# A change to a kernel

A Trainium2 kernel in Tile. Each change is traced through the code before it is run; then its result is given, and at the end why.

## The inputs

From the reference program:

~~~python
D_MODEL = 1024
BATCH = 1
SEQ = 1024
DEPTH = 2
N_MIXERS = 2
N_A_LAYERS = (DEPTH + N_MIXERS - 1) // N_MIXERS
N_B_LAYERS = DEPTH // N_MIXERS
SSM_EXPAND = 2
D_INNER = SSM_EXPAND * D_MODEL
HEAD_DIM = 64
N_HEADS = D_INNER // HEAD_DIM
N_GROUPS = 4
HEADS_PER_GROUP = N_HEADS // N_GROUPS
D_STATE = 128
SSM_CONV = 4
CONV_DIM = D_INNER + 2 * N_GROUPS * D_STATE
D_IN_PROJ = 2 * D_INNER + 2 * N_GROUPS * D_STATE + N_HEADS
CHUNK = 128
DT_MIN = 0.001
DT_MAX = 0.1
CONV_KERNEL = 31
D_FF = -(-8 * D_MODEL // (3 * 256)) * 256
EPS = 1e-5
kernel_name = "hybrid_ssd_conformer_trunk"
_drawn_inputs = setup_inputs
def setup_inputs(seed: int = 0) -> dict:
    key = jax.random.key(seed)
    ks = iter(jax.random.split(key, 40))
    def nrm(shape, scale):
        return jax.random.normal(next(ks), shape, jnp.float32) * scale
    na, nb = N_A_LAYERS, N_B_LAYERS
    x = nrm((BATCH, SEQ, D_MODEL), 1.0)
    u = jax.random.uniform(next(ks), (na, N_HEADS), jnp.float32)
    dt0 = jnp.exp(u * (math.log(DT_MAX) - math.log(DT_MIN)) + math.log(DT_MIN))
    dt0 = jnp.maximum(dt0, 1e-4)
    ssm_dt_bias = dt0 + jnp.log(-jnp.expm1(-dt0))
    ssm_a_log = jnp.log(jax.random.uniform(next(ks), (na, N_HEADS), jnp.float32, 1.0, 16.0))
    return {
        "x": x,
        "ssm_norm": 1.0 + nrm((na, D_MODEL), 0.05),
        "ssm_w_in": nrm((na, D_MODEL, D_IN_PROJ), D_MODEL ** -0.5),
        "ssm_conv_w": nrm((na, SSM_CONV, CONV_DIM), SSM_CONV ** -0.5),
        "ssm_conv_b": nrm((na, CONV_DIM), 0.02),
        "ssm_dt_bias": ssm_dt_bias,
        "ssm_a_log": ssm_a_log,
        "ssm_d": 1.0 + nrm((na, N_HEADS), 0.1),
        "ssm_gate_norm": 1.0 + nrm((na, D_INNER), 0.05),
        "ssm_w_out": nrm((na, D_INNER, D_MODEL), D_INNER ** -0.5),
        "cv_norm": 1.0 + nrm((nb, D_MODEL), 0.05),
        "cv_w_pw1": nrm((nb, D_MODEL, 2 * D_MODEL), D_MODEL ** -0.5),
        "cv_b_pw1": nrm((nb, 2 * D_MODEL), 0.02),
        "cv_dw_w": nrm((nb, CONV_KERNEL, D_MODEL), CONV_KERNEL ** -0.5),
        "cv_dw_b": nrm((nb, D_MODEL), 0.02),
        "cv_ln_g": 1.0 + nrm((nb, D_MODEL), 0.05),
        "cv_ln_b": nrm((nb, D_MODEL), 0.02),
        "cv_w_pw2": nrm((nb, D_MODEL, D_MODEL), D_MODEL ** -0.5),
        "cv_b_pw2": nrm((nb, D_MODEL), 0.02),
        "ffn_norm": 1.0 + nrm((DEPTH, D_MODEL), 0.05),
        "ffn_w_gate": nrm((DEPTH, D_MODEL, D_FF), D_MODEL ** -0.5),
        "ffn_w_up": nrm((DEPTH, D_MODEL, D_FF), D_MODEL ** -0.5),
        "ffn_w_down": nrm((DEPTH, D_FF, D_MODEL), D_FF ** -0.5),
        "final_norm": 1.0 + nrm((D_MODEL,), 0.05),
    }
def setup_inputs(seed=0):
    import zlib
    import numpy as np
    out = dict(_drawn_inputs(seed))
    spreads = {}
    factors = {'cv_norm': 2.73, 'cv_b_pw1': 6.642, 'cv_dw_b': 11.923, 'cv_ln_b': 7.398, 'cv_b_pw2': 4.492}
    for name, (base, spread) in spreads.items():
        noise = np.random.default_rng([zlib.crc32(name.encode()), seed]).standard_normal(out[name].shape)
        drawn = base * np.exp(spread * noise) if base else spread * noise
        out[name] = __import__('jax').numpy.asarray(drawn.astype(out[name].dtype))
    for name, factor in factors.items():
        out[name] = (out[name] * factor).astype(out[name].dtype)
    return out
~~~

## The kernel

This version passes the check below. Parts that the changes do not touch are left out, as marked.

~~~python
from collections import deque
from contextlib import ExitStack
import concourse.bass as bass
import concourse.tile as tile
from concourse import mybir
from concourse.masks import make_identity
F32 = mybir.dt.float32
F32R = mybir.dt.float32r
AF = mybir.ActivationFunctionType
ALU = mybir.AluOpType
AX = mybir.AxisListType
PSUM = bass.MemoryType.PSUM
P = 128
L = 1024
D = 1024
T = 512
KD = D // P
NG = 4
NZ = T // P
DFF = 2816
NF = DFF // P
EPS = 1e-5
_PAR = [("ssm_norm", 8), ("conv_w", 96), ("conv_b", 24), ("gate", 16), ("dskip", 16),
        ("cv_norm", 8), ("b_pw1", 16), ("dw_w", 248), ("dw_b", 8), ("ln_g", 8), ("ln_b", 8),
        ("b_pw2", 8), ("ffn_norm", 16), ("final", 8), ("a_log", 32), ("dt_bias", 1)]
PAR_OFF = {}
# ... lines 27 to 30 left out
PAR_N = _o
NBIG = 17
NHALF = 3
NSMALL = 6
AHEAD = 1
BOOST = 60
NR = 2
HALO = 30
TW = HALO + T
HT = T // 2
MM = 0.2315
MH = 0.119
class Slots:
    def __init__(self, pool, prefix, n, shape):
        self.pool, self.prefix, self.shape = pool, prefix, shape
        self.free = deque(range(n))
        self.own = {}
        self.cnt = 0
    def new(self, name, dt=F32):
        assert self.free, [x[2] for x in self.own.values()]
        i = self.free.popleft()
        self.cnt += 1
        t = self.pool.tile(self.shape, dt, tag=f"{self.prefix}{i}", name=f"{name}_{self.prefix}{self.cnt}")
        self.own[id(t)] = (i, t, name)
        return t
    def drop(self, *ts):
        for t in ts:
            i = self.own.pop(id(t))[0]
            self.free.append(i)
class Unit:
    def __init__(self, run, load=None, t=0.0, pre=()):
        self.run, self.load, self.t, self.pre, self.then = run, load, t, pre, None
def weave(main, fill):
    out, n, m, j = [], len(main), len(fill), 0
    for i, f in enumerate(main):
        out.append(f)
        want = (i + 1) * m // n
        out += fill[j:want]
        j = want
    return out
def put(q, *at):
    out = []
    for i in range(len(q) + 1):
        for k, units in at:
            if (k if k >= 0 else len(q) + k) == i:
                out += units
        out += q[i:i + 1]
    return out
def at(units, places):
    return [(p, units[i:i + 1] if i < len(places) - 1 else units[i:]) for i, p in enumerate(places)]
class Trunk:
    def __init__(self, ctx, tc, io):
        self.tc, self.nc, self.io = tc, tc.nc, io
        self.cp = ctx.enter_context(tc.tile_pool(name="cp", bufs=1))
        self.wp = ctx.enter_context(tc.tile_pool(name="wp", bufs=1))
        self.ps = ctx.enter_context(tc.tile_pool(name="ps", bufs=1, space=PSUM))
        self.banks(mm=(0, 1, 2, 3), ss=(4, 5, 6, 7))
        self.big = Slots(self.cp, "b", NBIG, [P, 4, T])
        self.half = Slots(self.cp, "x", NHALF, [P, 4, HT])
        self.small = Slots(self.cp, "s", NSMALL, [P, T])
        self.n = 0
        self.weng = None
    def nm(self, s):
        self.n += 1
        return f"{s}_{self.n}"
    def banks(self, **use):
        self.use, self.turn = use, dict.fromkeys(use, 0)
    def bank(self, tag):
        if tag not in self.use:
            tag = "all" if "all" in self.use else "mm"
        i = self.use[tag][self.turn[tag] % len(self.use[tag])]
        self.turn[tag] += 1
        return self.ps.tile([P, T], F32, tag=f"p{i}", name=self.nm(f"p{i}"))
    def bank2(self):
        return self.bank("all")
    def consts(self):
        nc, cp = self.nc, self.cp
        self.c_sf, self.c_sr = self.big.new("sf"), self.big.new("sr", F32R)
        ff, fr = (x.rearrange("p a t -> p (a t)") for x in (self.c_sf, self.c_sr))
        self.le, self.cw, self.gh, self.ea = ff[:, :P], ff[:, P:P + 120], ff[:, 256:272], ff[:, 272:304]
        self.dtns = [ff[:, 304 + 128 * i:432 + 128 * i] for i in range(2)]
        self.dtk = ff[:, 560:944].rearrange("p (i c) -> p i c", c=128)
        self.raws = [ff[:, 944 + 516 * i:944 + 516 * i + T + 3] for i in range(2)]
        self.gtr, self.sel = fr[:, :P], fr[:, P:P + 512].rearrange("p (q c) -> p q c", c=64)
        self.er = fr[:, 640:1664].rearrange("p (i t) -> p i t", t=T)
        self.dtr = fr[:, 1664:1920].rearrange("p (i c) -> p i c", c=128)
        self.ndt = self.nraw = 0
        self.par = cp.tile([P, PAR_N], F32, name="par")
        nc.sync.dma_start(self.par, self.io["par"])
        self.ident = cp.tile([P, P], F32, name="ident")
        make_identity(nc, self.ident)
        tmp = self.small.new("fill")
        one, gt = tmp[:, :P], tmp[:, P:2 * P]
        nc.gpsimd.memset(one, 1.0)
        self.onesr = cp.tile([P, P], F32R, name="onesr")
        nc.vector.tensor_copy(self.onesr, one)
        self.ones = self.onesr.bitcast(F32)
        nc.gpsimd.affine_select(out=self.le, in_=one, pattern=[[1, P]], compare_op=ALU.is_ge,
                                fill=0.0, base=0, channel_multiplier=-1)
        nc.gpsimd.affine_select(out=gt, in_=one, pattern=[[-1, P]], compare_op=ALU.is_gt,
                                fill=0.0, base=0, channel_multiplier=1)
        nc.vector.tensor_copy(self.gtr, gt)
        self.small.drop(tmp)
    def selects(self):
        nc = self.nc
        tmp = self.small.new("selo")
        selo = tmp.rearrange("h (q c) -> h q c", c=64)
        nc.gpsimd.memset(selo, 1.0)
        for g in range(NG):
            s = selo[32 * g:32 * g + 8]
            nc.gpsimd.affine_select(out=s, in_=s, pattern=[[1, 8], [0, 64]], compare_op=ALU.is_equal,
                                    fill=0.0, base=0, channel_multiplier=-1)
        nc.vector.tensor_copy(self.sel, selo)
        self.small.drop(tmp)
    def halves(self):
        nc, cp = self.nc, self.cp
        o = PAR_OFF["conv_w"]
        nc.vector.tensor_scalar(self.cw, self.par[:, o:o + 120], 0.5, None, op0=ALU.mult)
        self.spare = cp.tile([P, 1], F32, name="spare")
        self.halo = cp.tile([P, 8, HALO], F32, name="halo")
        o = PAR_OFF["gate"]
        nc.vector.tensor_scalar(self.gh, self.par[:, o:o + 16], 0.5, None, op0=ALU.mult)
    def warm(self, n):
        acc = self.bank("mm")
        for _ in range(n):
            self.nc.tensor.matmul(acc[:, :P], self.ones, self.ones, start=True, stop=True)
    def pcol(self, name, i, n=1):
        o = PAR_OFF[name] + i
        return self.par[:, o:o + n]
    def split(self, hi, lo, src, eng=None):
        self.nc.scalar.activation(hi, src, AF.Copy)
        (eng or self.nc.vector).tensor_tensor(lo, src, hi.bitcast(F32), ALU.subtract)
    def weight(self, src, kk, cols=P, into=None):
        nc = self.nc
        st = self.wp.tile([P, 8, P], F32, tag="wst", bufs=2, name=self.nm("wst"))
        stv = st.rearrange("p k c -> p (k c)")[:, :kk * cols].rearrange("p (k c) -> p k c", c=cols)
        nc.sync.dma_start(stv, src)
        out = []
        for k0 in range(0, kk, 4):
            n = min(4, kk - k0)
            if into is None:
                hi = self.wp.tile([P, 4, P], F32R, tag="whi", bufs=4, name=self.nm("whi"))
                lo = self.wp.tile([P, 4, P], F32R, tag="wlo", bufs=4, name=self.nm("wlo"))
            else:
                hi, lo = (into[:, i + k0 // 4].rearrange("p (k c) -> p k c", c=P) for i in (0, 2))
            self.split(hi[:, :n, :cols], lo[:, :n, :cols], stv[:, k0:k0 + n], self.weng)
            out += [(hi[:, k, :cols], lo[:, k, :cols]) for k in range(n)]
        return out
    def gemm(self, acc, w, rhs):
        n, tot = 0, 3 * len(w)
        for (wh, wl), (xh, xl) in zip(w, rhs):
            for a, b in ((wl, xh), (wh, xl), (wh, xh)):
                self.nc.tensor.matmul(acc, a, b, start=n == 0, stop=n == tot - 1)
                n += 1
    def sq_add(self, key, x, pool=False, add=None):
        nc = self.nc
        w = x.shape[-1]
        def square(to):
            if pool:
                nc.gpsimd.tensor_tensor(to, x, x, ALU.mult)
            else:
                nc.scalar.activation(to, x, AF.Square)
        if key not in self.sums:
            self.sums[key] = self.small.new("ssum")
            square(self.sums[key][:, :w])
            return
        s = self.sums[key][:, :w]
        q = self.small.new("sq")
        square(q[:, :w])
        (add or nc.vector).tensor_tensor(s, s, q[:, :w], ALU.add)
        self.small.drop(q)
    def sqrt_table(self, s):
        self.nc.scalar.activation(self.spare, s[:, :1], AF.Sqrt)
    def rstd_a(self, key, n, tag="ss", nz=NZ):
        nc = self.nc
        s = self.sums.pop(key)
        st = self.bank(tag)
        for z in range(nz):
            nc.tensor.matmul(st[:, z:z + 1], s[:, z * P:(z + 1) * P], self.ones[:, :1], start=True, stop=True)
        self.small.drop(s)
        w = self.cp.tile([P, 16], F32, tag="stat", bufs=3, name=self.nm("stat"))
# ... lines 212 to 218 left out
        rh = self.cp.tile([P, NZ], F32R, tag="rh", bufs=3, name=self.nm("rh"))[:, :nz]
        nc.vector.tensor_copy(rh, r)
        nc.vector.tensor_tensor(t, r, rh.bitcast(F32), ALU.subtract)
        dg = self.small.new("dgh", F32R), self.small.new("dgl", F32R)
        id4 = self.ident.unsqueeze(1).to_broadcast([P, nz, P])
# ... lines 224 to 226 left out
        return dg
    def rstd_b(self, dg, tag="ss", nz=NZ):
        bc = self.bank(tag)[:, :nz * P]
        for k, d in enumerate(dg):
            self.nc.tensor.matmul(bc, self.onesr, d[:, :nz * P], start=k == 0, stop=k == 1)
        self.small.drop(*dg)
        return bc
    def hv(self, b):
        return [self.h[b][d // 4][:, d % 4] for d in range(KD)]
    def norm_u(self, b, gname, g0=0, keep=None, pool=(), whole=False):
        nc = self.nc
        st = {}
        def first():
            st["dg"] = self.rstd_a(("h", b), D)
        def second(d0):
            if d0 == 0:
                st["bc"] = self.rstd_b(st["dg"])
                if keep is not None:
                    nc.scalar.activation(keep, st["bc"], AF.Copy)
                if b in self.UB:
                    self.big.drop(*self.UB.pop(b))
                self.U[b], self.UB[b] = [], []
                if whole:
                    self.RU[b] = [self.big.new("ru"), self.big.new("ru")]
            bigs = self.UB[b]
            for d in range(d0, d0 + 2):
                if d % 4 == 0:
                    bigs += [self.big.new("uhi", F32R), self.big.new("ulo", F32R)]
                hi, lo = bigs[-2][:, d % 4], bigs[-1][:, d % 4]
                t = self.RU[b][d // 4][:, d % 4] if whole else self.small.new("un")
                nc.vector.scalar_tensor_tensor(t, self.hv(b)[d], self.pcol(gname, g0 + d), st["bc"],
                                               op0=ALU.mult, op1=ALU.mult)
                self.split(hi, lo, t, nc.gpsimd if d in pool else None)
                if not whole:
                    self.small.drop(t)
                self.U[b].append((hi, lo))
        return [Unit(first)] + [Unit(lambda d=d: second(d)) for d in range(0, KD, 2)]
# ... lines 264 to 276 left out
    def drop_u(self, b):
        return Unit(lambda: self.big.drop(*self.UB.pop(b)))
    def load_x(self, b):
        for q in range(2):
            t = self.cp.tile([P, 4, T], F32, name=f"h{b}{q}")
            self.h[b].append(t)
            for j in range(4):
                self.nc.sync.dma_start(t[:, j], self.io["xT"][4 * q + j, :, b * T:(b + 1) * T])
    def x_sums(self, b):
        for x in self.hv(b):
            self.sq_add(("h", b), x, True, self.nc.gpsimd)
    def mixer_setup(self):
        nc = self.nc
# ... lines 290 to 297 left out
        self.EM = [self.c_em[:, 0], self.c_em[:, 1], self.c_ms[:, 3]]
        self.EB = self.c_em[:, 2:4].rearrange("p a (j z l) -> p (a j) z l", z=2, l=P)
        self.XDT = [self.c_xd[:, 0], self.c_xd[:, 1]]
        self.XDD = [self.c_xd[:, 2], self.c_xd[:, 3]]
        self.CBM, self.BTOK, self.HT = (self.c_ms[:, i] for i in range(3))
        self.nE = self.nA = 0
        self.carry = self.cp.tile([P, 24, 3], F32, name="carry")
        self.XS, self.SZ, self.YN = {}, {}, {}
    def dt_path(self, b, u=None, fac=None):
        st = {}
        def load():
            st["w"] = self.weight(self.io["w_dt"], 8, 32)
        def gemm():
            st["acc"] = self.bank("mm")
            self.gemm(st["acc"][:32], st["w"], self.U[b] if u is None else u)
        return [Unit(gemm, load), Unit(lambda: self.dt_pre(b, st["acc"], fac)), Unit(lambda: self.dt_post(b))]
    def dt_pre(self, b, acc, fac):
# ... lines 315 to 321 left out
        tp = self.bank("ss")
        for z in range(NZ):
            nc.tensor.transpose(tp[:, z * 32:(z + 1) * 32], raw[:32, z * P:(z + 1) * P], self.ident[:32, :32])
        self.small.drop(raw)
        dt = self.dtn = self.dtns[self.ndt % 2]
        self.ndt += 1
        sa, sb = self.small.new("dta"), self.small.new("dtb")
        v, m, e, t = (sa[:, 128 * i:128 * i + 128] for i in range(4))
        t2, p = (sb[:, 128 * i:128 * i + 128] for i in range(2))
        ts, tt, stt = nc.vector.tensor_scalar, nc.vector.tensor_tensor, nc.vector.scalar_tensor_tensor
        nc.vector.tensor_copy(v, tp[:, :128])
        ts(m, v, 0.0, None, op0=ALU.max)
        stt(e, m, -2.0, v, op0=ALU.mult, op1=ALU.add)
        nc.scalar.activation(e, e, AF.Exp)
        ts(t, e, 2.0, None, op0=ALU.add)
        nc.vector.reciprocal(t, t)
        tt(t, t, e, ALU.mult)
        tt(t2, t, t, ALU.mult)
        ts(p, t2, 1.0 / 15, None, op0=ALU.mult)
        for c in (13, 11, 9, 7, 5, 3):
            stt(p, p, 1.0 / c, t2, op0=ALU.add, op1=ALU.mult)
        stt(p, p, 1.0, t, op0=ALU.add, op1=ALU.mult)
        stt(dt, p, 2.0, m, op0=ALU.mult, op1=ALU.add)
        self.small.drop(sa, sb)
    def dt_post(self, b):
        nc, dt = self.nc, self.dtn
        tt, stt = nc.vector.tensor_tensor, nc.vector.scalar_tensor_tensor
        k, ar, ea = self.dtk, self.dtr, self.ea
        a, dd, et = (k[:, i] for i in range(3))
        nc.scalar.activation(ea, self.pcol("a_log", 0, 32), AF.Exp)
        stt(a.rearrange("p (z h) -> p z h", h=32), dt.rearrange("p (z h) -> p z h", h=32), -1.0,
            ea.unsqueeze(1).to_broadcast([P, NZ, 32]), op0=ALU.mult, op1=ALU.mult)
        nc.scalar.activation(ar[:, 0], a, AF.Copy)
        tt(ar[:, 1], a, ar[:, 0].bitcast(F32), ALU.subtract)
        q = self.bank("ss")
        nc.tensor.matmul(q[:, :128], self.gtr.bitcast(F32), a, start=True, stop=True)
        nc.tensor.matmul(q[:, 128:256], self.ones, a, start=True, stop=True)
        nc.scalar.activation(dd, q[:, :128], AF.Exp)
        tt(dd, dd, dt, ALU.mult)
        nc.scalar.activation(et, q[:, 128:256], AF.Exp)
        z3 = lambda x: x.rearrange("p (z h) -> p z h", h=32)
        self.dt, self.dd, self.et = z3(dt), z3(dd), z3(et)
        ap = self.small.new("apad")
        apz = ap.rearrange("p (z g h) -> p z g h", z=NZ, h=32)
        nc.gpsimd.memset(ap, 0.0)
        nc.gpsimd.tensor_copy(apz[:, :, :, :8], a.rearrange("p (z g h) -> p z g h", z=NZ, h=8))
        ac = self.bank("ss")
        for z in range(NZ):
            nc.tensor.matmul(ac[:, z * P:(z + 1) * P], ap[:, z * P:(z + 1) * P], self.le, start=True, stop=True)
        self.small.drop(ap)
        e = self.small.new("eacs")
        nc.scalar.activation(e, ac, AF.Exp)
        self.split(self.er[:, 0], self.er[:, 1], e)
        self.small.drop(e)
        self.ah, self.al = z3(ar[:, 0].bitcast(F32)), z3(ar[:, 1].bitcast(F32))
    def conv4(self, b, c, acc, dst, fac=None):
        nc = self.nc
        raw = self.raws[self.nraw % 2]
        self.nraw += 1
        if b == 0:
            nc.gpsimd.memset(raw[:, :3], 0.0)
        else:
            nc.gpsimd.tensor_copy(raw[:, :3], self.carry[:, c])
        if fac is None:
            nc.scalar.activation(raw[:, 3:], acc, AF.Copy)
        else:
            nc.vector.tensor_tensor(raw[:, 3:], acc, fac, ALU.mult)
        if b == 0:
            nc.gpsimd.tensor_copy(self.carry[:, c], raw[:, T:])
        v = self.small.new("v")
        w = lambda k: self.cw[:, 4 * c + k:4 * c + k + 1]
        nc.scalar.activation(v, raw[:, 3:], AF.Identity, scale=w(3), bias=self.cw[:, 96 + c:97 + c])
        for k in (2, 1, 0):
            nc.vector.scalar_tensor_tensor(v, raw[:, k:k + T], w(k), v, op0=ALU.mult, op1=ALU.add)
        nc.scalar.activation(dst, v, AF.Tanh)
        nc.vector.scalar_tensor_tensor(dst, dst, 1.0, v, op0=ALU.add, op1=ALU.mult)
        self.small.drop(v)
    def in_proj(self, i, u=None, fac=None):
        b, g = divmod(i, NG)
        par = i % 2
        W = {}
        def load(n):
            W[n] = self.weight(self.io["w_in"][10 * g + n], 8)
        def gemm(n):
            W["acc", n] = self.bank("mm")
            self.gemm(W["acc", n], W.pop(n), self.U[b] if u is None or n >= NR else u)
        def run(n):
            if ("acc", n) not in W:
# ... lines 410 to 413 left out
            elif n < 6:
                if n == 2:
                    self.XS[i] = self.big.new("xs")
                self.conv4(b, 4 * g + n - 2, acc, self.XS[i][:, n - 2], fac if n < NR else None)
            else:
                if n == 6:
                    self.SZ[i] = self.big.new("sz")
                s = self.SZ[i][:, n - 6]
                self.nc.scalar.activation(s, acc, AF.Tanh, scale=0.5)
                self.nc.vector.scalar_tensor_tensor(s, s, 1.0, acc, op0=ALU.add, op1=ALU.mult)
        units = [Unit(lambda n=n: run(n), lambda n=n: load(n)) for n in range(10)]
        if u is not None:
            return [Unit(lambda n=n: gemm(n), lambda n=n: load(n)) for n in range(NR)], [
                Unit(lambda n=n: run(n)) for n in range(NR)] + units[NR:]
        return units
    def ssd(self, i):
        nc = self.nc
        b, g = divmod(i, NG)
        par = i % 2
        BT, CT = self.c_bc[:, par], self.c_bc[:, 2 + par]
        H = self.c_H[:, g]
        zs = lambda z: slice(z * P, (z + 1) * P)
        hs = slice(8 * g, 8 * g + 8)
        st = {}
        tt = nc.vector.tensor_tensor
        r4 = lambda x: x.rearrange("p (j l) -> p j l", l=P)
        r8 = lambda x: x.rearrange("p (h q) -> p h q", q=64)
        head = lambda x, z: x[:, z, hs].unsqueeze(2).to_broadcast([P, 8, 64])
        first = lambda z: b == 0 and z == 0
        last = lambda z: b == 1 and z == NZ - 1
        def prep():
            cb = self.bank("ss")
            for z in range(NZ):
                nc.tensor.matmul(cb[:, zs(z)], BT[:, zs(z)], CT[:, zs(z)], start=True, stop=True)
            tt(r4(self.CBM), r4(cb), self.le.unsqueeze(1).to_broadcast([P, NZ, P]), ALU.mult)
            bt = self.bank("ss")
            for z in range(NZ):
                nc.tensor.transpose(bt[:, zs(z)], BT[:, zs(z)], self.ident)
            nc.scalar.activation(self.BTOK, bt, AF.Copy)
        def A(z):
            for q in range(2):
                amh, aml = self.c_am[:, self.nA % 2], self.c_am[:, 2 + self.nA % 2]
                self.nA += 1
                h4 = slice(8 * g + 4 * q, 8 * g + 4 * q + 4)
                lb = self.le.unsqueeze(1).to_broadcast([P, 4, P])
                nc.gpsimd.tensor_tensor(r4(amh), lb, self.ah[:, z, h4].unsqueeze(2).to_broadcast([P, 4, P]), ALU.mult)
                for k in range(4):
                    h = 8 * g + 4 * q + k
                    nc.scalar.activation(aml[:, zs(k)], self.le, AF.Copy, scale=self.al[:, z, h:h + 1])
                st["am", z, q] = (amh, aml)
            xt = self.bank("ss")
            for j in range(4):
                nc.tensor.transpose(xt[:, zs(j)], self.XS[i][:, j, zs(z)], self.ident)
            tt(r8(self.XDT[z % 2]), r8(xt), head(self.dt, z), ALU.mult)
            if not last(z):
                tt(r8(self.XDD[z % 2]), r8(xt), head(self.dd, z), ALU.mult)
        def B(z):
            for q in range(2):
                amh, aml = st.pop(("am", z, q))
                sg = self.bank("ss")
                nc.tensor.matmul(sg, self.gtr, aml, start=True, stop=False)
                nc.tensor.matmul(sg, self.gtr, amh, start=False, stop=True)
                E = self.EM[self.nE % 3]
                self.nE += 1
                nc.scalar.activation(E, sg, AF.Exp)
                tt(r4(E), r4(E), self.CBM[:, zs(z)].unsqueeze(1).to_broadcast([P, 4, P]), ALU.mult)
                st["m", z, q] = E
        def decay(z):
            w = slice(z * P, (z + 2) * P)
            for a in range(2):
                eb = self.bank("ss")
                for j in range(2):
                    gp = slice(32 * g, 32 * g + 8)
                    lt = self.sel.rearrange("p q c -> p (q c)")[gp, zs(2 * a + j)]
                    o = eb[:, 2 * P * j:2 * P * (j + 1)]
                    nc.tensor.matmul(o, lt, self.er[gp, 1, w], start=True, stop=False)
                    nc.tensor.matmul(o, lt, self.er[gp, 0, w], start=False, stop=True)
                nc.scalar.activation(self.c_em[:, 2 + a], eb, AF.Copy)
        def C(z):
            XS, SZ = self.XS[i], self.SZ[i]
            EB = self.EB[:, :, z % 2]
            if not first(z):
                O = self.bank("ss")
                for j in range(4):
                    nc.tensor.matmul(O[:, zs(j)], H[:, zs(j)], CT[:, zs(z)], start=True, stop=True)
                tt(EB, EB, r4(O), ALU.mult)
            Y = self.bank("ss")
            for q in range(2):
                E = st.pop(("m", z, q))
                for r in range(4):
                    hh = 4 * q + r
                    po = 64 * (hh % 2)
                    nc.tensor.matmul(Y[po:po + 64, zs(hh // 2)], self.XDT[z % 2][:, hh * 64:(hh + 1) * 64],
                                     E[:, zs(r)], start=True, stop=True)
            if not last(z):
                S = self.bank("ss")
                nc.tensor.matmul(S, self.BTOK[:, zs(z)], self.XDD[z % 2], start=True, stop=True)
                if first(z):
                    nc.scalar.activation(H, S, AF.Copy)
                else:
                    nc.gpsimd.tensor_tensor(r8(self.HT), r8(H), head(self.et, z), ALU.mult)
                    tt(H, self.HT, S, ALU.add)
            if not first(z):
                tt(EB, EB, r4(Y), ALU.add)
            for j in range(4):
                src = Y[:, zs(j)] if first(z) else EB[:, j]
                nc.vector.scalar_tensor_tensor(EB[:, j], XS[:, j, zs(z)], self.pcol("dskip", 4 * g + j), src,
                                               op0=ALU.mult, op1=ALU.add)
            tt(SZ[:, :, zs(z)], SZ[:, :, zs(z)], EB, ALU.mult)
            if z == 0:
                self.sums["g", i] = self.small.new("gsum")
            sq = self.small.new("gsq")
            nc.scalar.activation(r4(sq), SZ[:, :, zs(z)], AF.Square, scale=0.5)
            nc.vector.tensor_reduce(self.sums["g", i][:, zs(z)], sq.rearrange("p (j l) -> p l j", l=P),
                                    axis=AX.X, op=ALU.add)
            self.small.drop(sq)
        def t1():
            self.big.drop(self.XS.pop(i))
            st["dg"] = self.rstd_a(("g", i), 512)
        def t2():
            SZ = self.SZ.pop(i)
            bc = self.rstd_b(st["dg"])
            yh, yl = self.big.new("yh", F32R), self.big.new("yl", F32R)
            for j in range(4):
                nc.vector.scalar_tensor_tensor(SZ[:, j], SZ[:, j], self.gh[:, 4 * g + j:4 * g + j + 1], bc,
                                               op0=ALU.mult, op1=ALU.mult)
                self.split(yh[:, j], yl[:, j], SZ[:, j])
            self.big.drop(SZ)
            self.YN[i] = (yh, yl)
        steps = [prep, lambda: A(0), lambda: (B(0), decay(0)), lambda: A(1)]
        for z in range(NZ):
            steps.append(lambda z=z: (C(z), decay(2)) if z == 1 else C(z))
            if z + 1 < NZ:
                steps.append(lambda z=z: B(z + 1))
            if z + 2 < NZ:
                steps.append(lambda z=z: A(z + 2))
        return [Unit(f) for f in steps + [t1, t2]]
    def w_out(self, i):
        b, g = divmod(i, NG)
        W = {}
        def load(d):
            W[d] = self.weight(self.io["w_out"][8 * g + d], 4)
        def run(d):
            yh, yl = self.YN[i]
            acc = self.bank("mm")
            self.gemm(acc, W.pop(d), [(yh[:, j], yl[:, j]) for j in range(4)])
            h = self.hv(b)[d]
            self.nc.vector.tensor_tensor(h, h, acc, ALU.add)
            if g == NG - 1:
                self.sq_add(("h", b), h)
            if d == KD - 1:
                self.big.drop(yh, yl)
        return [Unit(lambda d=d: run(d), lambda d=d: load(d)) for d in range(KD)]
    def sums_u(self, b):
        nc = self.nc
        tt, stt = nc.vector.tensor_tensor, nc.vector.scalar_tensor_tensor
        lo, hi = slice(HT, T), slice(0, HT)
        f32 = lambda x: x.bitcast(F32)
        def join(q):
            if q == 0:
                self.RU[b] = [self.big.new("ru"), self.big.new("ru")]
            h, l = self.UB[b][2 * q:2 * q + 2]
            for j in (slice(0, 2), slice(2, 4)):
                tt(self.RU[b][q][:, j], f32(h[:, j]), f32(l[:, j]), ALU.add)
        def keep(name, x):
            t = self.big.new("tu", F32R)
            v = t.rearrange("p a (x y) -> p (a x) y", y=HT)
            self.split(v[:, :4], v[:, 4:], x)
            self.TU[b][name] = [(v[:, k], v[:, 4 + k]) for k in range(4)]
            self.TB[b].append(t)
        def first():
            r0, r1 = self.RU[b]
            self.TU[b], self.TB[b] = {}, []
            tt(r0[:, :, lo], r0[:, :, lo], r0[:, :, hi], ALU.subtract)
            tt(r0[:, :, hi], r0[:, :, hi], r1[:, :, hi], ALU.subtract)
            stt(r1[:, :, hi], r0[:, :, lo], -1.0, r1[:, :, hi], op0=ALU.mult, op1=ALU.subtract)
            keep("t2", r1[:, :, hi])
        def second():
            r0, r1 = self.RU[b]
            keep("n3", r0[:, :, hi])
            tt(r1[:, :, lo], r1[:, :, lo], r1[:, :, hi], ALU.add)
            keep("t4", r1[:, :, lo])
            self.big.drop(r1)
        def last():
            r0, (uh, ul) = self.RU.pop(b)[0], self.UB[b][:2]
            self.split(uh[:, :, hi], ul[:, :, hi], r0[:, :, lo])
            self.big.drop(r0)
            for name, k0, c in (("b11", 0, lo), ("t1", 0, hi), ("b21", 4, lo), ("b22", 4, hi)):
                self.TU[b][name] = [(h[:, c], l[:, c]) for h, l in self.U[b][k0:k0 + 4]]
        return [Unit(lambda q=q: join(q)) for q in range(2) if b not in self.whole] + [
            Unit(first), Unit(second), Unit(last)]
    def seven(self, b, src, done):
        nc = self.nc
        W, A = {}, {}
        tt, add, sub = nc.vector.tensor_tensor, ALU.add, ALU.subtract
        def fetch():
            W["q"] = self.big.new("wq")
            nc.sync.dma_start(W["q"], src.rearrange("p a k c -> p a (k c)"))
        def sums():
            q, s = W["q"], self.big.new("ws")
            W["s"] = s
            tt(s[:, 1:3], q[:, 0:4:3], q[:, 2:3].to_broadcast([P, 2, T]), add)
            tt(s[:, 0], q[:, 0], s[:, 2], add)
            tt(s[:, 3], q[:, 1], s[:, 0], add)
        def pair(n0, n1, x, last):
            w = self.big.new("wh", F32R)
            self.split(w[:, 0:2], w[:, 2:4], x)
            for i, n in enumerate((n0, n1)):
                W[n] = [tuple(w[:, i + o, k * P:(k + 1) * P] for o in (0, 2)) for k in range(4)]
            W["big", last] = w
        def wa():
            pair("a11", "a12", W["q"][:, 0:2], "a12")
        def wb():
            pair("s2", "s3", W["s"][:, 0:2], "s3")
            hi = self.wp.tile([P, 4, P], F32R, tag="whi", bufs=4, name=self.nm("whi"))
            lo = self.wp.tile([P, 4, P], F32R, tag="wlo", bufs=4, name=self.nm("wlo"))
            flat = lambda x: x.rearrange("p k c -> p (k c)")
            self.split(flat(hi), flat(lo), W["q"][:, 3])
            W["a22"] = [(hi[:, k], lo[:, k]) for k in range(4)]
            self.big.drop(W.pop("q"))
        def wc():
            pair("s1", "s4", W["s"][:, 2:4], "s4")
            self.big.drop(W.pop("s"))
        def product(wn, un, to, more=False):
            n = 0
            for (wh, wl), (xh, xl) in zip(W.pop(wn), self.TU[b][un]):
                for x, y in ((wl, xh), (wh, xl), (wh, xh)):
                    nc.tensor.matmul(to, x, y, start=n == 0 and not more, stop=n == 11, skip_group_check=True)
                    n += 1
            if ("big", wn) in W:
                self.big.drop(W.pop(("big", wn)))
        def p1():
            a, c = self.bank("gs"), self.bank("gs")
            A["a"], A["e"], A["c"] = a[:, :HT], c[:, :HT], c[:, HT:]
            product("a11", "b11", A["a"])
            A["s"] = self.small.new("vw")
            A["v"], A["u"] = A["s"][:, :HT], A["s"][:, HT:]
            nc.scalar.activation(A["v"], A["a"], AF.Copy)
        def p2():
            product("a12", "b21", A["e"])
            A["x"] = self.half.new("hx")
            tt(A["x"][:, 1], A["v"], A["e"], add)
        def p6():
            product("s2", "t2", A["a"], True)
            nc.scalar.activation(A["u"], A["a"], AF.Copy)
        def p7():
            product("s3", "n3", A["c"])
        def p5():
            product("s1", "t1", A["a"], True)
            nc.scalar.activation(A["v"], A["a"], AF.Copy)
            tt(A["x"][:, 2], A["c"], A["v"], sub)
        def p3():
            product("s4", "b22", A["a"], True)
            done(A["a"], (A["x"],))
        def p4():
            product("a22", "t4", A["c"], True)
            tt(A["x"][:, 3], A["c"], A["u"], sub)
            self.small.drop(A.pop("s"))
            done(None, (A["x"],))
        t = 12 * MH
        return {1: Unit(p1, t=t, pre=((12, fetch), (4.5, wa))), 2: Unit(p2, t=t),
                6: Unit(p6, t=t, pre=((9, sums), (4.5, wb))), 7: Unit(p7, t=t),
                5: Unit(p5, t=t, pre=((4.5, wc),)), 3: Unit(p3, t=t), 4: Unit(p4, t=t)}
    def ffn(self, l, f0, nf, blocks, done=(), halves=False, fast=False):
        nc = self.nc
        hid, W = {b: [] for b in blocks}, {}
        def hl(b, f):
            t = hid[b][f // 2]
            return t[:, f % 2], t[:, 2 + f % 2]
        def load_gu(f, s):
            p, m = divmod(f0 + f, 2)
            W[f, s] = self.weight(self.io["w_gu"][l, p, s, :, 2 * m:2 * m + 2].rearrange("p a k c -> p (a k) c"), 8)
# ... lines 686 to 700 left out
        def gate(f, quarter, rest):
            x = W["x", f] = rest[0]
            if quarter is not None:
                nc.scalar.activation(x[:, 0], quarter, AF.Silu)
            else:
                nc.scalar.activation(x[:, 1:], x[:, 1:], AF.Silu)
        def up(f, quarter, rest):
            b, y = blocks[0], rest[0]
            x = W["x", f]
            if quarter is not None:
                nc.vector.tensor_tensor(x[:, 0], x[:, 0], quarter, ALU.mult)
                return
            nc.vector.tensor_tensor(x[:, 1:], x[:, 1:], y[:, 1:], ALU.mult)
            t = self.big.new("hid", F32R)
            hid[b].append(t)
            self.split(t[:, 0:2], t[:, 2:4], x.rearrange("p (m n) c -> p m (n c)", n=2))
            self.half.drop(W.pop(("x", f)), y)
        def load_dn(d):
            keep = self.big.new("wdn", F32R) if halves else None
            W["d", d] = self.weight(self.io["w_dn"][l, d, :, f0:f0 + nf], nf, into=keep)
        def dn(d, c, part):
            w = W["d", d]
            if d == 1 and done:
# ... lines 724 to 742 left out
    def chain(self, *parts):
        out = list(parts[0][0])
        for (_, dn), nxt in zip(parts, parts[1:] + (None,)):
            out += nxt[0][:2] + dn + nxt[0][2:] if nxt else dn
        return out
    def chain7(self, *parts, free, hold, lag=4, gap=2):
        first, parts = (parts[:1], parts[1:]) if not isinstance(parts[0][0][0], dict) else ((), parts)
# ... lines 750 to 780 left out
    def cin(self, j):
        return self.ci[j // 3].rearrange("p a t -> p (a t)")[:, j % 3 * TW:(j % 3 + 1) * TW]
    def pw1(self, b):
        nc = self.nc
        W = {}
        def load(j, s):
            W[j, s] = self.weight(self.io["w_pw1"][j, :, s], 8)
# ... lines 788 to 833 left out
    def cnorm(self, b):
# ... lines 835 to 837 left out
        def total():
            s = st["s"] = self.small.new("msum")
            c = cs()
            nc.vector.tensor_tensor(s, c[0], c[1], ALU.add)
            for x in c[2:]:
                nc.vector.tensor_tensor(s, s, x, ALU.add)
        def center(j0):
            if j0 == 0:
                st["mu"] = self.bank2()
                nc.tensor.matmul(st["mu"], self.ones, st["s"], start=True, stop=True)
                self.small.drop(st["s"])
            for c in cs()[j0:j0 + 4]:
                nc.vector.scalar_tensor_tensor(c, st["mu"], -1.0 / D, c, op0=ALU.mult, op1=ALU.add)
                self.sq_add(("c", b), c)
        def first():
            st["dg"] = self.rstd_a(("c", b), D)
        def second(j0):
# ... lines 855 to 858 left out
            for j in range(j0, j0 + 2):
# ... lines 860 to 862 left out
                nc.vector.tensor_tensor(c, c, st["bc"], ALU.mult)
                nc.scalar.activation(c, c, AF.Silu, scale=self.pcol("ln_g", j), bias=self.pcol("ln_b", j))
                hi, lo = bigs[-2][:, j % 4], bigs[-1][:, j % 4]
                self.split(hi, lo, c)
                self.LU[b].append((hi, lo))
                if j % 4 == 3:
                    self.big.drop(self.co[b][j // 4])
        return ([Unit(total)] + [Unit(lambda j=j: center(j)) for j in (0, 4)] + [Unit(first)]
                + [Unit(lambda j=j: second(j)) for j in range(0, 8, 2)])
    def pw2(self, b):
        nc = self.nc
        W = {}
        def load(d):
            W[d] = self.weight(self.io["w_pw2"][d], 8)
        def run(d):
            acc = self.bank2()
            self.gemm(acc, W.pop(d), self.LU[b])
            h = self.hv(b)[d]
            nc.vector.scalar_tensor_tensor(h, acc, self.pcol("b_pw2", d), h, op0=ALU.add, op1=ALU.add)
            self.sq_add(("h", b), h)
            if d == KD - 1:
                self.big.drop(*self.LB[b])
        return [Unit(lambda d=d: run(d), lambda d=d: load(d), 24 * MM) for d in range(KD)]
    def final(self, b, part=()):
        nc = self.nc
        st = {}
        n = T // 2 if part else T
        t0 = part[0] if part else 0
        def first():
            st["dg"] = self.rstd_a(("h", b) + part, D, nz=n // P)
        def second():
            bc = self.rstd_b(st["dg"], nz=n // P)
            for d in range(KD):
                h = self.hv(b)[d][:, t0:t0 + n]
                nc.vector.scalar_tensor_tensor(h, h, self.pcol("final", d), bc, op0=ALU.mult, op1=ALU.mult)
                nc.sync.dma_start(self.io["yT"][d, :, b * T + t0:b * T + t0 + n], h)
        return [Unit(first), Unit(second)]
    def run(self):
        nc = self.nc
        self.h = {0: [], 1: []}
        self.U, self.UB, self.TU, self.TB, self.RU, self.sums, self.LU, self.LB = ({} for _ in range(8))
        self.whole = set()
        self.ci, self.co = [], {0: [], 1: []}
        call = lambda f, *a: Unit(lambda: f(*a))
        self.consts()
        self.mixer_setup()
        fac = self.small.new("fac")
        raw = []
        dt = self.dt_path(0, raw, fac)
        early, ip = self.in_proj(0, raw, fac)
        dt[0].load()
        self.load_x(0)
        self.warm(10)
        early[0].load()
        u, rb = self.raw_u(0, "ssm_norm")
        self.halves()
        raw += u
        nu = self.norm_u(0, "ssm_norm", 0, fac, (0, 1, 3, 5, 7))
        dt[0].load = early[0].load = None
        q = dt[:1] + nu + early + [call(lambda: self.big.drop(*rb))] + dt[1:] + [call(self.selects)] + ip[:NR]
        q += [call(lambda: self.small.drop(fac))] + ip[NR:]
        q += [call(self.load_x, 1)]
        for i in range(8):
            wo = self.w_out(i - 1) if i else []
            post = []
            if i == 3:
                dtp = self.dt_path(1)
                ip = self.in_proj(4)
                n1 = self.norm_u(1, "ssm_norm")
                fill = [self.drop_u(0)] + put(wo, *at(n1, (0, 2, 3, 4, 6))) + dtp[:1] + ip[:1] + dtp[1:2] + ip[1:]
                post = dtp[2:]
            elif i < 7:
                ip = self.in_proj(i + 1)
                fill = ([call(self.x_sums, 1)] if i == 2 else []) + ip[:3] + wo + ip[3:]
            else:
                ag, ad = self.ffn(0, 18, 4, [0])
                fill = [self.drop_u(1)] + put(wo, *at(self.norm_u(0, "ffn_norm"), (2, 4, 5, 6, 8))) + ag[:6]
            q += weave(self.ssd(i), fill) + post
        q += [Unit(lambda: self.big.drop(*self.mix_bigs)), call(self.phase, 8)]
        fast = lambda *a, **k: self.ffn(*a, fast=True, **k)
        su = self.sums_u(0)
        q += ag[6:] + put(weave(self.w_out(7), ad), *at(su, (1, 3, 5, 8, 16)))
        n1 = self.norm_u(1, "ffn_norm")
        c = self.chain7(fast(0, 0, 6, [0]), fast(0, 6, 6, [0]), fast(0, 12, 4, [0]), fast(0, 16, 2, [0], [0]), free=0, hold=5)
        q += [call(self.phase7)] + put(c, *at(n1, (-11, -9, -7, -5, -3))) + [call(self.phase, 8)]
        n0 = self.norm_u(0, "cv_norm")
        p1, cv = self.pw1(0), self.conv31(0, 1000)
        c = self.chain(self.ffn(0, 8, 7, [1]), self.ffn(0, 15, 7, [1]))
        q += put(c[:2], *at(n0, (0, 1))) + [call(self.phase, 6, nc.gpsimd)]
        for j in range(8):
            q += p1[2 * j:2 * j + 2] + (cv[j:j + 1] if j < 4 else [])
        ln, p2 = self.cnorm(0), self.pw2(0)
        q += cv[4:] + put(c[2:], *at(ln, (-10, -9, -8, -6, -4, -3, -2, -1)))
        q += [call(self.phase, 8)]
        q += put(p2, *at(self.sums_u(1), (2, 3, 4, 5, 6)))
        n0 = self.norm_u(0, "ffn_norm", 8)
        c = self.chain7(fast(0, 0, 6, [1]), fast(0, 6, 2, [1], [1]), free=1, hold=6)
        q += [call(self.phase7)] + put(c, *at(n0, (-13, -11, -9, -7, -5))) + [call(self.phase, 8)]
        n1 = self.norm_u(1, "cv_norm")
        p1, cv = self.pw1(1), self.conv31(1, 1200)
        c = self.chain(self.ffn(1, 0, 7, [0]), self.ffn(1, 7, 7, [0]))
        q += put(c[:2], *at(n1, (0, 1))) + [call(self.phase, 6, nc.gpsimd)]
        for j in range(8):
            q += p1[2 * j:2 * j + 2] + (cv[j:j + 1] if j < 4 else [])
        ln, p2 = self.cnorm(1), self.pw2(1)
        q += cv[4:] + put(c[2:], *at(ln, (-10, -9, -8, -6, -4, -3, -2, -1)))
        q += [call(self.phase, 8)]
        self.whole = {1}
        q += put(p2, *at(self.sums_u(0), (2, 3, 4, 5, 6)))
        n1 = self.norm_u(1, "ffn_norm", 8, whole=True)
        c = self.chain7(fast(1, 14, 6, [0]), fast(1, 20, 2, [0], [0]), free=0, hold=5)
        q += [call(self.phase7)] + put(c, *at(n1, (-13, -11, -9, -7, -5)))
        f0, f1, f2 = self.final(0), self.final(1, (0,)), self.final(1, (HT,))
        c = self.chain7(self.ffn(1, 0, 2, [1]), fast(1, 2, 6, [1]), fast(1, 8, 6, [1]), fast(1, 14, 4, [1]),
                        fast(1, 18, 4, [1], [1], True), free=1, hold=4)
        q += put(c, *at(self.sums_u(1), (1, 2, 4)), (2, f0[:1]), (3, f0[1:]), (-7, f1[:1]), (-5, f1[1:])) + f2
        self.emit(q)
    def phase7(self):
        self.banks(gs=(0, 1, 2, 3), ss=(4,), all=(5, 6, 7))
        self.weng = None
    def phase(self, n, weng=None):
        self.banks(all=tuple(range(n)), cv=tuple(range(n, 8)))
        self.weng = weng
    def emit(self, q):
        loads = [k for k, u in enumerate(q) if u.load]
        done = 0
        begin, early = 0.0, []
        for k, u in enumerate(q):
            early += [(begin - lead, fn) for lead, fn in u.pre]
            u.begin = begin
            begin += u.t
        early.sort(key=lambda x: x[0])
        def ahead(fn):
            keep = self.tc.cur_priority
            self.tc.cur_priority = keep - BOOST
            fn()
            self.tc.cur_priority = keep + (self.tc.cur_priority - keep + BOOST)
        for k, u in enumerate(q):
            while early and early[0][0] <= u.begin + 1e-6:
                ahead(early.pop(0)[1])
            while done < len(loads) and (loads[done] <= k or (sum(1 for x in loads[:done] if x >= k) < 1 + AHEAD
# ... lines 1004 to 1009 left out
def build(nc, tc, io):
    with ExitStack() as ctx:
        Trunk(ctx, tc, io).run()
def layout(inputs):
# ... lines 1014 to 1016 left out
    def tiles(w, k):
        return w.reshape(k, P, -1, P).transpose(2, 1, 0, 3)
    pieces = {
# ... lines 1020 to 1034 left out
        "dt_bias": np.tile(f["ssm_dt_bias"][0], 4).reshape(P, 1),
# ... lines 1036 to 1054 left out
def kernel(**inputs):
# ... lines 1056 to 1060 left out
    for name, a in arrays.items():
        io[name] = nc.dram_tensor(name, a.shape, mybir.dt.from_np(a.dtype), kind="ExternalInput").ap()
    io["yT"] = nc.dram_tensor("yT", (KD, P, L), F32, kind="ExternalOutput").ap()
# ... lines 1064 to 1068 left out
~~~

## The check

Each version is built for the chip and then run in the instruction-level simulator with its race detector on. The run must end, and the outputs must be finite and agree with the reference within bounds. A version can fail by a data race, a semaphore race, a deadlock, NaN or inf, wrong values, a read of memory that it has not written, or a refusal by the build. The simulator fills memory that was never written with NaN and refuses most reads of bytes that still belong to an earlier tile. Tile gives a tile its slot at its first write; tiles of one tag take their slots in the order in which the code first writes them, while other ready work may be reordered; a deadlock over slots is found when the kernel is built.

## Change 1, to the kernel above

~~~diff
--- before.py
+++ after.py
@@ -112,8 +112,9 @@
         self.dtk = ff[:, 560:944].rearrange("p (i c) -> p i c", c=128)
         self.raws = [ff[:, 944 + 516 * i:944 + 516 * i + T + 3] for i in range(2)]
         self.gtr, self.sel = fr[:, :P], fr[:, P:P + 512].rearrange("p (q c) -> p q c", c=64)
-        self.er = fr[:, 640:1664].rearrange("p (i t) -> p i t", t=T)
-        self.dtr = fr[:, 1664:1920].rearrange("p (i c) -> p i c", c=128)
+        self.er = fr[:, 640:1152]
+        self.dtr = fr[:, 1152:1408].rearrange("p (i c) -> p i c", c=128)
+        self.part = ff[:, 1976:1978]
         self.ndt = self.nraw = 0
         self.par = cp.tile([P, PAR_N], F32, name="par")
         nc.sync.dma_start(self.par, self.io["par"])
@@ -133,15 +134,21 @@
         self.small.drop(tmp)
     def selects(self):
         nc = self.nc
-        tmp = self.small.new("selo")
-        selo = tmp.rearrange("h (q c) -> h q c", c=64)
-        nc.gpsimd.memset(selo, 1.0)
-        for g in range(NG):
-            s = selo[32 * g:32 * g + 8]
-            nc.gpsimd.affine_select(out=s, in_=s, pattern=[[1, 8], [0, 64]], compare_op=ALU.is_equal,
-                                    fill=0.0, base=0, channel_multiplier=-1)
-        nc.vector.tensor_copy(self.sel, selo)
-        self.small.drop(tmp)
+        tmp = [self.small.new("selo"), self.small.new("selp")]
+        nc.gpsimd.memset(self.part, 1.0)
+        for k, t in enumerate(tmp):
+            selo = t.rearrange("h (q c) -> h q c", c=64)
+            nc.gpsimd.memset(t, 1.0)
+            for g in range(NG):
+                s = selo[32 * g:32 * g + 16]
+                nc.gpsimd.affine_select(out=s, in_=s, pattern=[[1, 8], [0, 64]], compare_op=ALU.is_equal,
+                                        fill=0.0, base=8 * k, channel_multiplier=-1)
+                m = self.part[32 * g:32 * g + 16, k:k + 1]
+                nc.gpsimd.affine_select(out=m, in_=m, pattern=[[0, 1]], compare_op=ALU.is_ge,
+                                        fill=0.0, base=-8 * k + 7 * (1 - k), channel_multiplier=2 * k - 1)
+        nc.vector.tensor_tensor(self.sel, tmp[0].rearrange("h (q c) -> h q c", c=64),
+                                tmp[1].rearrange("h (q c) -> h q c", c=64), ALU.add)
+        self.small.drop(*tmp)
     def halves(self):
         nc, cp = self.nc, self.cp
         o = PAR_OFF["conv_w"]
@@ -364,15 +371,20 @@
         ap = self.small.new("apad")
         apz = ap.rearrange("p (z g h) -> p z g h", z=NZ, h=32)
         nc.gpsimd.memset(ap, 0.0)
-        nc.gpsimd.tensor_copy(apz[:, :, :, :8], a.rearrange("p (z g h) -> p z g h", z=NZ, h=8))
+        for k in range(2):
+            nc.gpsimd.tensor_copy(apz[:, :, :, 8 * k:8 * k + 8], a.rearrange("p (z g h) -> p z g h", z=NZ, h=8))
         ac = self.bank("ss")
         for z in range(NZ):
             nc.tensor.matmul(ac[:, z * P:(z + 1) * P], ap[:, z * P:(z + 1) * P], self.le, start=True, stop=True)
         self.small.drop(ap)
         e = self.small.new("eacs")
         nc.scalar.activation(e, ac, AF.Exp)
-        self.split(self.er[:, 0], self.er[:, 1], e)
-        self.small.drop(e)
+        x = self.small.new("ehi", F32R)
+        nc.scalar.activation(x, e, AF.Copy)
+        tt(e, e, x.bitcast(F32), ALU.subtract)
+        nc.vector.tensor_scalar(e, e, self.part[:, 1:2], None, op0=ALU.mult)
+        stt(self.er, x.bitcast(F32), self.part[:, 0:1], e, op0=ALU.mult, op1=ALU.add)
+        self.small.drop(e, x)
         self.ah, self.al = z3(ar[:, 0].bitcast(F32)), z3(ar[:, 1].bitcast(F32))
     def conv4(self, b, c, acc, dst, fac=None):
         nc = self.nc
@@ -464,6 +476,9 @@
             xt = self.bank("ss")
             for j in range(4):
                 nc.tensor.transpose(xt[:, zs(j)], self.XS[i][:, j, zs(z)], self.ident)
+            for j in range(4):
+                x = self.XS[i][:, j, zs(z)]
+                nc.scalar.activation(x, x, AF.Copy, scale=self.pcol("dskip", 4 * g + j))
             tt(r8(self.XDT[z % 2]), r8(xt), head(self.dt, z), ALU.mult)
             if not last(z):
                 tt(r8(self.XDD[z % 2]), r8(xt), head(self.dd, z), ALU.mult)
@@ -483,11 +498,9 @@
             for a in range(2):
                 eb = self.bank("ss")
                 for j in range(2):
-                    gp = slice(32 * g, 32 * g + 8)
+                    gp = slice(32 * g, 32 * g + 16)
                     lt = self.sel.rearrange("p q c -> p (q c)")[gp, zs(2 * a + j)]
-                    o = eb[:, 2 * P * j:2 * P * (j + 1)]
-                    nc.tensor.matmul(o, lt, self.er[gp, 1, w], start=True, stop=False)
-                    nc.tensor.matmul(o, lt, self.er[gp, 0, w], start=False, stop=True)
+                    nc.tensor.matmul(eb[:, 2 * P * j:2 * P * (j + 1)], lt, self.er[gp, w], start=True, stop=True)
                 nc.scalar.activation(self.c_em[:, 2 + a], eb, AF.Copy)
         def C(z):
             XS, SZ = self.XS[i], self.SZ[i]
@@ -515,17 +528,14 @@
                     tt(H, self.HT, S, ALU.add)
             if not first(z):
                 tt(EB, EB, r4(Y), ALU.add)
-            for j in range(4):
-                src = Y[:, zs(j)] if first(z) else EB[:, j]
-                nc.vector.scalar_tensor_tensor(EB[:, j], XS[:, j, zs(z)], self.pcol("dskip", 4 * g + j), src,
-                                               op0=ALU.mult, op1=ALU.add)
+            tt(EB, r4(Y) if first(z) else EB, XS[:, :, zs(z)], ALU.add)
             tt(SZ[:, :, zs(z)], SZ[:, :, zs(z)], EB, ALU.mult)
             if z == 0:
                 self.sums["g", i] = self.small.new("gsum")
             sq = self.small.new("gsq")
             nc.scalar.activation(r4(sq), SZ[:, :, zs(z)], AF.Square, scale=0.5)
-            nc.vector.tensor_reduce(self.sums["g", i][:, zs(z)], sq.rearrange("p (j l) -> p l j", l=P),
-                                    axis=AX.X, op=ALU.add)
+            tt(sq[:, :2 * P], sq[:, :2 * P], sq[:, 2 * P:], ALU.add)
+            tt(self.sums["g", i][:, zs(z)], sq[:, :P], sq[:, P:2 * P], ALU.add)
             self.small.drop(sq)
         def t1():
             self.big.drop(self.XS.pop(i))
@@ -919,7 +929,7 @@
         raw += u
         nu = self.norm_u(0, "ssm_norm", 0, fac, (0, 1, 3, 5, 7))
         dt[0].load = early[0].load = None
-        q = dt[:1] + nu + early + [call(lambda: self.big.drop(*rb))] + dt[1:] + [call(self.selects)] + ip[:NR]
+        q = dt[:1] + nu + early + [call(lambda: self.big.drop(*rb))] + [call(self.selects)] + dt[1:] + ip[:NR]
         q += [call(lambda: self.small.drop(fac))] + ip[NR:]
         q += [call(self.load_x, 1)]
         for i in range(8):
~~~

### Trace

1. The hunks, in order.
 - consts: `self.er` shrinks to `fr[:, 640:1152]`, `self.dtr` moves to `fr[:, 1152:1408]`, and `self.part = ff[:, 1976:1978]` is new.
 - selects: two small tiles, `selo` and `selp`, 16 partitions per group, and masks into `part`.
 - dt_post: `apad` receives `a` twice, and `er` is built through `ehi` and `part`.
 - A: four in-place ScalarE scalings of an `XS` chunk by `dskip`.
 - decay: one matmul over 16 rows replaces two over 8.
 - C: one add replaces four `scalar_tensor_tensor`; two adds replace `tensor_reduce`.
 - run: `selects` moves before `dt[1:]`.

2. Column ranges. A big tile has 4*512 = 2048 columns. In `ff`, `raws[1]` starts at 944+516 = 1460 and is 515 wide, so it ends at 1975. `part` at 1976:1978 touches neither it nor the end. In `fr`, `gtr` is 0:128, `sel` 128:640, `er` 640:1152 and `dtr` 1152:1408. These are disjoint. `er` is now two-dimensional; its printed readers are `self.er[gp, w]` in decay and the write in dt_post, and both use that form. The mixer_setup lines are partly left out.

3. Select masks. The old call kept 1.0 where q - p == 0, with p counted from the slice start. Does base `8 * k` do the same for the copy? At k=0, rows 0..7 keep q = p, and rows 8..15 would need q = 8..15, which do not exist, so they are filled with 0. At k=1 the condition is q - p + 8 == 0: rows 8..15 keep q = p - 8, and rows 0..7 are 0. The sum has a one at p=q and at p=q+8. Both tiles are fully memset first, so rows 16..31 of a group hold 2, finite and outside `gp`. The values 0, 1 and 2 are exact in the F32R output.

4. Row masks. For k=0 the base is 7 and the multiplier -1: 7-p >= 0 keeps rows 0..7. For k=1 the base is -8 and the multiplier 1: rows 8..15 stay 1. Column k of `part` alone is altered. The slices start at 0, 32, 64, 96 and end at 112 at most. Each 16-row slice belongs to one Q7 core, and Tile orders the accesses in any case. The memset of `part` precedes them.

5. Who writes `part` before dt_post reads it? The list is now `dt[:1] + nu + early`, the drop of `rb`, `selects`, then `dt[1:]`. dt_post is in `dt[1:]`, so the write comes first in program order. For b=1, dt_post is in `post` after ssd(3); no printed writer touches 1976:1978 between.

6. Duplicate rows. `apz[:, :, :, 8*k:8*k+8]` has shape [P,4,4,8], the same as the view of `a`. `ap` is zeroed first. In the matmul, column 32g+8k+h of `ap` becomes output partition 32g+8k+h, so rows 8..15 repeat rows 0..7. Other rows give exp(0) = 1, no NaN.

7. Arithmetic of `er`. `x` is the rounded high part, and `e` becomes the remainder. On rows 0..7, `part[:,1]` is 0 and `part[:,0]` is 1: result hi. On rows 8..15: 0*hi + remainder, rounded on the F32R write, which is the old low part. Are these operands legal? They are SBUF tensors with a [P,1] F32 pointer scalar, all starting at partition 0, so VectorE may take them and no quadrants differ. All sources are finite, so multiplying by 0 cannot make NaN.

8. decay. `lt` is [16,128] and the moving slice is [16,256], both starting at 32g, both F32R. For output head q the product is hi[q] + lo[q], equal to the two former passes. The two j matmuls write columns 0:256 and 256:512 of one bank, each with start and stop. The Trainium skill, on PSUM, says that `first_mm` clears bits and not data, so j=1 leaves the j=0 result intact, and neither accumulates afterwards.

9. Small slots. In selects, `fac` is live among the printed holders; two more make 3 of 6 (raw_u is partly left out). The norm sums were popped by rstd_a, and `dg` was dropped by rstd_b. In dt_post `ap` is dropped before `e`, and `x` adds one: 3 with `fac`. For b=1 after ssd(3), `gsum` was popped in t1 and the `("h",1)` sum in norm_u, leaving room. Each holder's last use precedes its drop, so the next tile of that tag waits only on earlier code. No slot cycle forms.

10. In-place scaling of `XS`. Could a transpose or XDT see scaled data? In A(z) the four transposes read chunk z first; the activations follow in code, and Tile tracks that write-after-read. XDT and XDD read `xt` in PSUM, which already holds the unscaled transpose. Is a chunk scaled twice? The steps give A(0), A(1), after C(0) A(2), after C(1) A(3): once each. C(z) comes after A(z) every time. A(2) scales columns 256:384 and C(1) reads 128:256, disjoint. The next group's in_proj writes another big tile. `AF.Copy` with a pointer scale is the form already used for `aml`, so the operand is accepted.

11. C's addition. For i=0, z=0, `EB` = Y + D*XS, with one PSUM input and one SBUF input, within the limit of one from PSUM. The shapes are [P,4,128] three times. For z=1, and for z=3, `EB` already holds the decayed state term plus Y, then gains D*XS. `first(z)` is false for b=1, where `EB` is written by decay and then multiplied by O. The removed loop gave the same sum: D multiplies only `XS`, per partition and j, with `pcol("dskip", 4*g+j)` unchanged.

12. The square sum. `sq` is laid out j-major. The first add gives j0+j2 in 0:128 and j1+j3 in 128:256; the second adds these into the `gsum` slice. The first add's output coincides exactly with its first input, so elements are read where they are written. All four j are counted once, and all four z slices are written before t1 reads them. Only rounding order differs.

13. Cross-engine effects. The removed reduction's dependencies are replaced by Tile's own on `sq` and `gsum`. dt_post for b=1 rewrites `er` after decay(2) of ssd(3) in code, and the tracked access orders it. PSUM use falls by matmuls only; the bank rotation sequence is unchanged, since selects takes no bank.

14. Weighing. No step found a fault. The riskiest new access is the in-place write of `XS` in A, closed by the transposes standing before it and by C(z) alone reading the chunk later. Next is `part`, closed by moving `selects` before `dt[1:]`. The remaining doubt is the builder's acceptance of the [16,1] `affine_select` and the left-out lines. The version is expected to pass.

Verdict before the run: it passes the check (chance of passing: 88 in 100).

### Result

The version passed the check.

## Why change 1 passed

A near version read memory that it had not written, or went out of bounds:

~~~text
RuntimeError: Attempt to read data for sbuf tensor sf_b1_64 (id: 6) accessed memory that's uninitialized
~~~

From that version to this one:

~~~diff
--- before.py
+++ after.py
@@ -930,5 +930,5 @@
         nu = self.norm_u(0, "ssm_norm", 0, fac, (0, 1, 3, 5, 7))
         dt[0].load = early[0].load = None
-        q = dt[:1] + nu + early + [call(lambda: self.big.drop(*rb))] + dt[1:] + [call(self.selects)] + ip[:NR]
+        q = dt[:1] + nu + early + [call(lambda: self.big.drop(*rb))] + [call(self.selects)] + dt[1:] + ip[:NR]
         q += [call(lambda: self.small.drop(fac))] + ip[NR:]
         q += [call(self.load_x, 1)]
~~~

`dt_post` now reads `self.part[:, 1:2]` and `self.part[:, 0:1]` when it builds `self.er`. `part` is `ff[:, 1976:1978]`, inside the big tile named `sf`, and `raws[1]` ends at 1975, so no other printed view writes those two columns. Their only printed writer is `selects`: `nc.gpsimd.memset(self.part, 1.0)`, then the masks.

The queue line decides the case. `[call(self.selects)] + dt[1:]` emits the memset and masks before `dt_post`, the last unit of `dt[1:]`. Tile tracks dependencies in the order in which the code traces accesses. It can make a read wait for an earlier write, but it has no write to wait for when the writer comes later.

The near version differs only there: `dt[1:] + [call(self.selects)]`. Its message names `sf_b1_64` and uninitialized memory. It does not name the instruction; the likely reader is the `tensor_scalar` on `self.part[:, 1:2]`, or the `stt` after it. In the kernel before the change the late `selects` was harmless, because it wrote only `self.sel`, first read in `decay`, and `dt_post` read neither `sel` nor `part`. The rule comes from the check and the message: bytes must be written before they are read.

The trace in hindsight. The forecast was right. Step 5 decided it: it asked who writes `part` before `dt_post` and closed that with the new queue order; step 2 added that 1460 + 515 = 1975 leaves the two columns untouched. Step 14 ranked the in-place `XS` scaling above `part`; steps 5 and 10 close both. Steps 2, 5 and 9 rested partly on left-out lines of `mixer_setup` and `raw_u`. The pass settles, for the build and simulator, the doubt over the [16, 1] `affine_select` and the small slots. A run on the chip: not run.

To carry over. When a change gives an existing routine a new mask or constant held in a shared tile, find that view's only writer and compare its place in the emission order with the first new reader, since a setup step that was late enough before may now come too late.
